# A change to a kernel

A Trainium2 kernel in Tile. Each change is traced through the code before it is run; then its result is given, and at the end why.

## The inputs

From the reference program:

~~~python
D_MODEL = 1024
BATCH = 1
SEQ = 1024
DEPTH = 1
DA_HEADS = 8
DA_HEAD_DIM = 64
DA_V_DIM = 2 * DA_HEAD_DIM
DA_QK_WIDTH = 2 * DA_HEADS * DA_HEAD_DIM
DA_WIDTH = DA_HEADS * DA_V_DIM
GLA_HEADS = 4
GLA_K_DIM = 128
GLA_V_DIM = 256
GLA_QK_WIDTH = GLA_HEADS * GLA_K_DIM
GLA_WIDTH = GLA_HEADS * GLA_V_DIM
GLA_GATE_RANK = 16
GLA_GATE_NORMALIZER = 16.0
GLA_CHUNK = 64
MIX_WIDTH = DA_WIDTH + GLA_WIDTH
Q_BLOCK = 128
NORM_EPS = 1e-6
IN_SPLITS = (DA_QK_WIDTH, DA_QK_WIDTH, DA_WIDTH, DA_WIDTH,
             GLA_QK_WIDTH, GLA_QK_WIDTH, GLA_WIDTH, GLA_WIDTH, GLA_GATE_RANK)
IN_WIDTH = sum(IN_SPLITS)
kernel_name = "hymba_diffattn_gla_sandwich"
_drawn_inputs = setup_inputs
def setup_inputs(seed: int = 0) -> dict:
    key = jax.random.key(seed)
    ks = jax.random.split(key, 14)
    f32 = jnp.float32
    L = DEPTH
    return {
        "x": jax.random.normal(ks[0], (BATCH, SEQ, D_MODEL), f32),
        "pre_norm_g": 1.0 + 0.02 * jax.random.normal(ks[1], (L, D_MODEL), f32),
        "post_norm_g": 1.0 + 0.02 * jax.random.normal(ks[2], (L, D_MODEL), f32),
        "w_in": jax.random.normal(ks[3], (L, D_MODEL, IN_WIDTH), f32) * D_MODEL ** -0.5,
        "w_gk_up": jax.random.normal(ks[4], (L, GLA_GATE_RANK, GLA_QK_WIDTH), f32) * GLA_GATE_RANK ** -0.5,
        "b_gk": 0.01 * jax.random.normal(ks[5], (L, GLA_QK_WIDTH), f32),
        "lambda_q1": 0.1 * jax.random.normal(ks[6], (L, DA_HEAD_DIM), f32),
        "lambda_k1": 0.1 * jax.random.normal(ks[7], (L, DA_HEAD_DIM), f32),
        "lambda_q2": 0.1 * jax.random.normal(ks[8], (L, DA_HEAD_DIM), f32),
        "lambda_k2": 0.1 * jax.random.normal(ks[9], (L, DA_HEAD_DIM), f32),
        "attn_subln_g": 1.0 + 0.02 * jax.random.normal(ks[10], (L, DA_V_DIM), f32),
        "gla_norm_g": 1.0 + 0.02 * jax.random.normal(ks[11], (L, GLA_V_DIM), f32),
        "w_out": jax.random.normal(ks[12], (L, MIX_WIDTH, D_MODEL), f32) * MIX_WIDTH ** -0.5,
    }
def setup_inputs(seed=0):
    import zlib
    import numpy as np
    out = dict(_drawn_inputs(seed))
    spreads = {}
    factors = {'post_norm_g': 3.944,
     'b_gk': 8.0,
     'lambda_q1': 4.685,
     'lambda_k2': 8.0,
     'attn_subln_g': 5.6,
     'gla_norm_g': 5.111}
    for name, (base, spread) in spreads.items():
        noise = np.random.default_rng([zlib.crc32(name.encode()), seed]).standard_normal(out[name].shape)
        drawn = base * np.exp(spread * noise) if base else spread * noise
        out[name] = __import__('jax').numpy.asarray(drawn.astype(out[name].dtype))
    for name, factor in factors.items():
        out[name] = (out[name] * factor).astype(out[name].dtype)
    return out
~~~

## The kernel

This version passes the check below. Parts that the changes do not touch are left out, as marked.

~~~python
from contextlib import ExitStack, nullcontext
import concourse.bass as bass
import concourse.tile as tile
from concourse import mybir
from concourse.masks import make_identity
from concourse._compat import with_exitstack
F32 = mybir.dt.float32
F32R = mybir.dt.float32r
AF = mybir.ActivationFunctionType
ALU = mybir.AluOpType
PSUM = bass.MemoryType.PSUM
P = 128
S = 1024
D = 1024
NT = S // P
KT = D // P
HB = 4
DA_HEADS = 8
GLA_HEADS = 4
EPS = 1e-6
BIG = 1e30
LAM_INIT = 0.2
QA, KA, VA, GA, QB, KB, VB, GB, GKL = 0, 1024, 2048, 3072, 4096, 4608, 5120, 6144, 7168
GK_RANK = 16
QSCALE = 128.0 ** -0.5
# ... lines 26 to 43 left out
):
    nc = tc.nc
    act, dve, pool, pe, sp = nc.scalar, nc.vector, nc.gpsimd, nc.tensor, nc.sync
    def fp(t):
        return t.bitcast(F32)
    def cols(half):
        return slice(half * 512, half * 512 + 512)
    const = ctx.enter_context(tc.tile_pool(name="const", bufs=1))
    pre_g = const.tile([P, KT], F32, name="pre_g")
    ident = const.tile([P, P], F32, name="ident")
    make_identity(nc, ident)
    eps_t = const.tile([P, 1], F32, name="eps_t")
    pool.memset(eps_t, EPS)
    ones = const.tile([P, P], F32R, name="ones")
    pool.memset(fp(ones), 1.0)
    NZ = 512
    maskt = const.tile([P, NZ + P], F32, name="maskt")
# ... lines 61 to 65 left out
    dsteps = [const.tile([P, NT], F32, name=f"dstep{g}") for g in range(GLA_HEADS)]
    bgk = const.tile([P, GLA_HEADS], F32, name="bgk")
    sub_g = const.tile([P, 1], F32, name="sub_g")
    gla_g = const.tile([P, 2], F32, name="gla_g")
    lam = const.tile([P, 1], F32, name="lam")
    lams = const.tile([P, 2], F32, name="lams")
# ... lines 72 to 84 left out
    psum = ctx.enter_context(tc.tile_pool(name="psum", bufs=1, space=PSUM))
    def bank(i, shape, name):
        return psum.tile(shape, F32, tag=f"b{i}", name=name)
    free = list(range(8))
    def take_bank(shape, name):
        i = free.pop(0)
        return bank(i, shape, name), i
    def mm(*a, **k):
        tc.keep_in_program_order(pe.matmul(*a, **k))
    def tr(dst, src):
        tc.keep_in_program_order(pe.transpose(dst, src, ident))
    edge = ctx.enter_context(tc.tile_pool(name="edge", bufs=1, side="right"))
    pool.memset(edge.tile([P, 120], F32, name="edge"), 0.0)
    hw = ctx.enter_context(tc.tile_pool(name="hw", bufs=1, side="right", reuse_waits="tile"))
    hpool_cm = tc.tile_pool(name="hpool", bufs=1, side="right")
    hpool = hpool_cm.__enter__()
    H = {}
    def block(n):
        if n not in H:
            pool_h, pieces = (hpool, 1) if n in ("s3", "s4") else (hw, 2)
            H[n] = [
                [
                    pool_h.tile(
# ... lines 108 to 114 left out
    def at(part, j):
        per = HB // len(part)
        return part[j // per][:, j % per]
    for n in ("h11", "h12"):
        block(n)
    kp = ctx.enter_context(tc.tile_pool(name="kp", bufs=1))
    ap_cm = tc.tile_pool(name="ap", bufs=1)
    ap = ap_cm.__enter__()
    def t2k(tag, bufs, name, dt=F32, shape=(P, 512)):
        return ap.tile(list(shape), dt, tag=tag, name=name, bufs=bufs)
    def t_c(name, dt=F32):
        return t2k("c", 4, name, dt)
    def t_st(name, dt=F32):
        return t2k("st", 4, name, dt)
# ... lines 129 to 133 left out
    for h in (0, 4):
        pairs += [("VA", h, VA + h * P), ("VA", h + 2, VA + h * P + 256)]
        pairs += [(n, h + 2, c + h * P + 256) for n, c in (("KA", KA), ("QA", QA)) if not h]
        pairs += [(n, 4, c + 512) for n, c in (("KA", KA), ("QA", QA)) if h]
    pairs += [("GA", g, GA + g * P) for g in range(0, DA_HEADS, 2)]
    pairs += [("KA", 6, KA + 768), ("QA", 6, QA + 768)]
    def wide(p):
        return pairs[p][0] in ("VA", "VB")
    raws = {}
    def load_raw(p, halves=(0, 1)):
        if p >= len(pairs):
            return
        c0 = pairs[p][2]
        for kh in halves:
            if kh not in raws.setdefault(p, {}):
                r = ap.tile([P, HB, 256], F32, tag="raw", name="w_raw", bufs=4)
                rows = slice(kh * 512, kh * 512 + 512)
                sp.dma_start(r, w_in[0, rows, c0 : c0 + 256].rearrange("(k p) c -> p k c", p=P))
                raws[p][kh] = r
    EARLY = 5
    order = [(0, 1), (1, 1), (0, 2), (1, 2), (2, 1), (3, 1), (2, 2), (3, 2), (4, 1), (4, 2)]
    n_early = len(order)
    y, z = len(pairs) - 2, len(pairs) - 1
    groups = []
    for p in range(y):
        if wide(p) and p % 2:
            groups[-1].append(p)
        else:
            groups.append([p])
    for prev, group in zip([[]] + groups, groups):
        for n in (1, 2, 5, 6, 4, 7):
            if (group[0], n) not in order[:n_early]:
                order += [(p, n) for p in group]
            if n == (7 - len(group) if group[0] < EARLY else 2):
                order += [(p, 3) for p in prev]
    i = order.index((1, 4))
    order[i : i + 2] = order[i + 1], order[i]
    order += [(y, 1), (y, 2), (y - 1, 3), (y, 5), (z, 1), (z, 2), (z, 5), (y, 6), (z, 6), (y, 4)]
    order += [(y, 7), (z, 4), (z, 7), (y, 3), (z, 3)]
    LEAD = 8
    ws, ws_wide, early = {}, {}, {}
    def load_early(p):
        c0 = pairs[p][2]
        if wide(p):
            early[p] = [kp.tile([P, HB, 256], F32, tag=f"ks{i}", name="w_early") for i in range(2)]
        else:
            r = kp.tile([P, 2, HB, P], F32, tag="ks0", name="w_early")
            early[p] = [r[:, 0], r[:, 1]]
        for kh, r in enumerate(early[p]):
            rows = slice(kh * 512, kh * 512 + 512)
            n = 256 if wide(p) else P
            sp.dma_start(r, w_in[0, rows, c0 : c0 + n].rearrange("(k p) c -> p k c", p=P))
    def prepare(i):
        if i >= len(order) or i in ws:
            return
        if i < 4:
            act_ins, dve_ins = normed[0][:2]
            with tc.issue_after(act_ins.ins), tc.issue_after(dve_ins.ins):
                make_weights(i)
        else:
            make_weights(i)
    def fetch_raw(p, n, i):
        if not wide(p):
            load_raw(p)
            if i >= n_early:
                load_raw(p + 1)
        elif p >= 4 or p == 0:
            load_raw(p)
            if p and n == 1:
                load_raw(p + 1)
            if n == 4:
                load_raw(p + 2, (0,))
                if p == 0:
                    load_raw(3, (0,))
            elif n == 7:
                if p == 0:
                    load_raw(3, (1,))
                else:
                    load_raw(p + 2, (1,))
        else:
            if n == 5:
                load_raw(2, (1,))
            elif n == 4:
                load_raw(4, (0,))
            elif n == 7:
                load_raw(4, (1,))
    def make_weights(i):
        p, n = order[i]
        if wide(p) and p % 2:
            ws[i] = ws_wide[p - 1, n]
            return
        if p in early and n < 3:
            src = early[p][n - 1]
        else:
            fetch_raw(p, n, i)
            if wide(p):
                (b11, b21), (b12, b22) = ([raws[q].get(kh) for kh in range(2)] for q in (p, p + 1))
            else:
                top, bot = raws[p][0], raws[p][1]
                b11, b12 = top[:, :, :P], top[:, :, P:]
                b21, b22 = bot[:, :, :P], bot[:, :, P:]
            def sub(dst, a, b):
                dve.tensor_tensor(dst, a, b, ALU.subtract)
                return dst
            if n == 5:
                src = sub(b11, b12, b11)
            elif n == 6:
                src = sub(b11, b22, b11)
            elif n == 4:
                src = sub(b21, b21, b11)
            elif n == 7:
                src = sub(b12, b22, b12)
            else:
                src = {1: b11, 2: b21, 3: b22}[n]
        if wide(p):
            w = [ap.tile([P, HB, 256], F32R, tag="ring", name="w", bufs=NRING) for _ in range(2)]
            ws_wide[p, n] = w
        else:
            w2 = ap.tile([P, 2, HB, P], F32R, tag="ring", name="w", bufs=NRING)
            w = [w2[:, 0], w2[:, 1]]
        act.copy(w[0], src)
        dve.tensor_tensor(w[1], src, fp(w[0]), ALU.subtract)
        ws[i] = w
    LEFT = {1: "h11", 2: "h12", 3: "s4", 4: "h22", 5: "s1", 6: "s2", 7: "s3"}
    NRING = 5
    def multiply(i, ps, start):
        p, n = order[i]
        hi, lo = H[LEFT[n]]
        w = ws.pop(i)
        if not wide(p):
            for j, (a, b) in enumerate(((0, hi), (1, hi), (0, lo))):
                for k in range(HB):
                    mm(
                        ps, w[a][:, k, :], at(b, k),
                        start=(start and j == 0 and k == 0), stop=(j == 2 and k == HB - 1),
                        skip_group_check=not start,
                    )
            return
        for j, (a, b) in enumerate(((0, hi), (1, hi), (0, lo))):
            for k in range(HB):
                for t in range(2):
                    c = (p % 2 * 2 + t) * P
                    mm(
                        ps[:, t * 256 : t * 256 + 256], at(b, k)[:, c : c + P], w[a][:, k, :],
                        start=(start and j == 0 and k == 0 and t == 0),
                        stop=(j == 2 and k == HB - 1), skip_group_check=True,
                    )
    decs = {}
    def take(kind, n, half, unit, c):
        cs = cols(half)
        if kind in ("QA", "KA"):
            h = n + unit
            ending = made[0] > len(order) - LEAD
            if ending and order[made[0] - 1][1] == 7:
                raw = ap.tile([P, 2, 512], F32R, tag="raw", name="qk_st", bufs=4)
                hi, lo = raw[:, 0], raw[:, 1]
            else:
                hi, lo = t_st("qk_hi", F32R), c.bitcast(F32R)
            scale = -0.125 if kind == "QA" else 1.0
            act.activation(hi, c, AF.Copy, scale=scale)
            dve.scalar_tensor_tensor(lo, c, scale, fp(hi), ALU.mult, ALU.subtract)
            d = qk_d["q" if kind == "QA" else "k"][h]
            for t, src in enumerate((hi, lo)):
                for m in range(2):
                    ins = sp.dma_start(d[m, t, :, cs], fp(src)[64 * m : 64 * m + 64])
                    if ending:
                        tc.keep_in_program_order(ins)
        elif kind in ("GA", "GB"):
            g = t_st("g")
            act.activation(g, c, AF.Exp, scale=-1.0)
            act.activation(g, g, AF.Ln, bias=1.0)
            act.activation(g, g, AF.Exp, scale=-1.0)
            dve.tensor_tensor(c, c, g, ALU.mult)
            d = g_d[n + unit] if kind == "GA" else gg_d[n][unit]
            sp.dma_start(d[:, cs], c)
        elif kind == "QB":
            g = n + unit
            e_q, _ = decs[g]
            qd = t_st("gqd")
            dve.scalar_tensor_tensor(c, c, QSCALE, e_q[:, cs], ALU.mult, ALU.mult)
            dve.tensor_tensor(
                qd.rearrange("p (n i) -> p n i", i=P),
                c.rearrange("p (n i) -> p n i", i=P),
                dsteps[g][:, half * 4 : half * 4 + 4].unsqueeze(2).to_broadcast([P, 4, P]),
                ALU.mult,
            )
            for t, src in enumerate((c, qd)):
                sp.dma_start(gq_d[g][t, :, cs], src)
        else:
            g = n + unit
            dve.tensor_tensor(c, c, decs[g][1][:, cs], ALU.mult)
            sp.dma_start(gq_d[g][2, :, cs], c)
    def take_values(p, half, unit, p0, p1):
        kind, n, _ = pairs[p - p % 2]
        tiles = slice(half * 4 + p % 2 * 2, half * 4 + p % 2 * 2 + 2)
        p0, p1 = (t.rearrange("p (n u c) -> p u n c", u=2, c=P) for t in (p0, p1))
        if kind == "VB":
            st = t_st("gv_st").rearrange("p (u n c) -> p u n c", u=2, c=P)
            dve.tensor_tensor(st, p0, p1, ALU.add)
            for u in range(2):
                sp.dma_start(gv_d[n + unit][u, :, tiles, :], st[:, u])
        else:
            c, hi = t_c("c"), t_st("v_hi", F32R)
            c, hi, lo = (
                t.rearrange("p (u n c) -> p u n c", u=2, c=P) for t in (c, hi, c.bitcast(F32R))
            )
            dve.tensor_tensor(c, p0, p1, ALU.add)
            act.copy(hi, c)
            dve.tensor_tensor(lo, c, fp(hi), ALU.subtract)
            for t, src in enumerate((hi, lo)):
                for u in range(2):
                    sp.dma_start(v_d[n + 2 * unit + u][t, :, tiles, :], fp(src[:, u]))
    sums = {}
    def step(i):
        p, n = order[i]
        kind, m, _ = pairs[p]
        def snap(k, ps):
            other = k == "s3" and (wide(p) or p >= len(pairs) - 2)
            b[k] = t_c("s") if other else t2k("s", 4, "s")
            act.copy(b[k], ps)
        b = sums.setdefault(p, {})
        name = {1: "x", 2: "y", 5: "z", 6: "x", 4: "y", 7: "x", 3: "z"}[n]
        if n in (1, 2, 4, 5):
            b[name], b["i" + name] = take_bank([P, 512], name)
        ps = b[name]
        multiply(i, ps, n not in (6, 7, 3))
        def done(half, unit, p0, p1):
            if wide(p):
                return take_values(p, half, unit, p0, p1)
            c = t_c("c")
            dve.tensor_tensor(c, p0, p1, ALU.add)
            take(kind, m, half, unit, c)
        if n == 1:
            snap("s1", ps)
        elif n == 2:
            done(0, 0, ps, b["s1"])
            free.append(b["iy"])
        elif n == 6:
            snap("s2", ps)
        elif n == 7:
            snap("s3", ps)
            free.append(b["ix"])
            done(1, 1, b["z"], b["s3"])
            done(1, 0, b["y"], b["s3"])
            free.append(b["iy"])
        elif n == 3:
            done(0, 1, ps, b["s2"])
            free.append(b["iz"])
    dec_n = [0]
    def t_dec(name):
        dec_n[0] += 1
        return kp.tile([P, S], F32, tag=("k0", "k1", "q0", "q1")[dec_n[0] % 4], name=name)
    xs, x2 = [], []
    def load_x(st):
        if st < 4:
            if st % 2 == 0:
                tag = ("s3_hi0", "s3_lo0")[st // 2]
                x2.append(hpool.tile([P, 2, D], F32, tag=tag, name="x2"))
            xt = x2[-1][:, st % 2, :]
        else:
            xt = t_dec("xt")
        sp.dma_start(xt, x[0, st * P : (st + 1) * P, :])
        xs.append(xt)
    def scale_x(st, cs, engine=pool):
        x_cs = xs[st][:, cs]
        return engine.tensor_scalar(x_cs, x_cs, norms[st], 1.0, ALU.mult, ALU.mult)
    norms, normed = {}, []
    def norm_x(*sts):
        n = len(sts)
        ssq = const.tile([P, 4, n], F32, tag=f"ssq{sts[0]}", name="ssq", bufs=1)
        for i, st in enumerate(sts):
            junk = hw.tile([P, D], F32, tag=("s2_hi0", "s2_lo0")[st % 2], name="junk")
            ins = act.activation(
                junk, xs[st], AF.Square, scale=D**-0.5, accum_out=ssq[:, 0, i : i + 1]
            )
            if n == 1:
                tc.keep_in_program_order(ins)
        pin = tc.keep_in_program_order if n == 1 else None
        normed[:] = [rstd(nc, ssq[:, :, :n], ssq[:, 0, :n], eps_t, pin)]
        for i, st in enumerate(sts):
# ... lines 414 to 418 left out
    for st in range(4):
        load_x(st)
    sp.dma_start(pre_g, pre_norm_g[0].rearrange("(k p) -> p k", p=P))
    load_raw(0)
    for st in range(4, 8):
        load_x(st)
    load_raw(1)
    load_early(2)
    load_early(4)
    for st in range(4):
        norm_x(st)
    for st in range(4):
        scale_x(st, cols(1))
    def put(ps, k, dst, j):
        hi, lo = dst
        act.activation(at(hi, j), ps, AF.Copy, scale=pre_g[:, k : k + 1])
        dve.scalar_tensor_tensor(
            at(lo, j), ps, pre_g[:, k : k + 1], fp(at(hi, j)), ALU.mult, ALU.subtract
        )
    f1 = [hpool.tile([P, HB, 512], F32, tag=f"s4_{n}0", name=f"f1{n}") for n in ("hi", "lo")]
    def first(h):
        ps = [take_bank([P, 512], "xT") for _ in range(HB)]
# ... lines 441 to 444 left out
        hi, lo = H[("h11", "h12")[h]]
        for j in range(HB):
            put(ps[j][0], h * HB + j, (hi, lo), j)
            if h:
                act.activation(f1[h][:, j], ps[j][0], AF.Copy, scale=pre_g[:, h * HB + j : h * HB + j + 1])
            else:
                pool.tensor_tensor(f1[h][:, j], fp(at(hi, j)), fp(at(lo, j)), ALU.add)
            free.append(ps[j][1])
    def parts(n, j, f):
        hi, lo = block(n)
        act.copy(at(hi, j), f)
        dve.tensor_tensor(at(lo, j), f, fp(at(hi, j)), ALU.subtract)
    def blocks(j):
        pss = []
        for k in (j, j + HB):
            ps, i = take_bank([P, 512], "xT")
            for n in range(4):
                tr(ps[:, n * P : (n + 1) * P], xs[4 + n][:, k * P : (k + 1) * P])
            pss.append(ps)
            free.append(i)
        k = j + HB
        h21 = t_c("h21")
        act.activation(h21, pss[0], AF.Copy, scale=pre_g[:, j : j + 1])
        put(pss[1], k, block("h22"), j)
        s1 = t_c("s1")
        dve.scalar_tensor_tensor(s1, pss[1], pre_g[:, k : k + 1], h21, ALU.mult, ALU.add)
        parts("s1", j, s1)
        h11 = f1[0][:, j]
        dve.tensor_tensor(h21, h11, h21, ALU.subtract)
        dve.tensor_tensor(h11, s1, h11, ALU.subtract)
        parts("s2", j, h11)
        parts("s3", j, h21)
    made = [0]
    fill = []
    wo_todo = [(e % 16, dh) for e in range(8, 24) for dh in range(2)]
    wo_open = []
    def wo_step(n):
        if n in (1, 6) and wo_open:
            e, dh, raw = wo_open.pop()
            hi = t_c("wo_hi", F32R)
            act.copy(hi, raw)
            lo = raw.bitcast(F32R)
            dve.tensor_tensor(lo, raw, fp(hi), ALU.subtract)
            for t, src in enumerate((hi, lo)):
                sp.dma_start(wod[e][t][:, cols(dh)], fp(src))
        if n in (2, 4) and wo_todo:
            e, dh = wo_todo.pop(0)
            raw = ap.tile([P, 512], F32, tag="t4", name="wo_raw", bufs=1)
            sp.dma_start(raw, w_out[0, e * P : (e + 1) * P, cols(dh)])
            wo_open.append((e, dh, raw))
    def go(n):
        for _ in range(n):
            i = made[0]
            if i == len(order):
                return
            made[0] = i + 1
            for a in range(4):
                prepare(i + a)
            step(i)
            if order[i][0] > EARLY and not (wide(order[i][0]) and order[i][0] % 2):
                wo_step(order[i][1])
            if fill and next(fill[0], 0) == 0:
                fill.pop(0)
    prepare(0)
# ... lines 509 to 521 left out
    s4 = [kp.tile([P, 2, 512], F32, tag=f"k{i}", name="s4") for i in range(2)]
    for j in range(HB):
        dve.tensor_tensor(s4[j // 2][:, j % 2], f1[1][:, j], f1[0][:, j], ALU.subtract)
    for j in range(HB):
        parts("s4", j, s4[j // 2][:, j % 2])
    gkl = kp.tile([P, S], F32R, tag="ks0", name="gkl")
    ku = kp.tile([P, 2, 512], F32R, tag="ks1", name="ku")
    up, keep = ku[:, 0], fp(ku)[:, 1]
    def low_rank():
        R = GK_RANK
# ... lines 532 to 535 left out
        wl2 = kp.tile([P, KT + HB, 64], F32R, tag="q0", name="wl2")
# ... lines 537 to 539 left out
        pool.memset(fp(wl2), 0.0)
        dve.tensor_tensor(wd, wl[:, HB:], wl[:, :HB], ALU.subtract)
        for dst, src in ((wl2[:, :KT], wl), (wl2[:, KT:], wd)):
            dve.tensor_copy(dst[:, :, :R], src)
            dve.tensor_tensor(dst[:, :, 32 : 32 + R], src, fp(dst[:, :, :R]), ALU.subtract)
        pool.memset(fp(gkl), 0.0)
        pool.memset(fp(up), 0.0)
        dve.tensor_copy(up[0:R], gk_up)
        dve.tensor_copy(up[32 : 32 + R], gk_up)
        dve.tensor_tensor(up[64 : 64 + R], gk_up, fp(up[0:R]), ALU.subtract)
        dve.tensor_tensor(up[96 : 96 + R], gk_up, fp(up[0:R]), ALU.subtract)
        go(2)
        for half in range(2):
# ... lines 553 to 555 left out
            for part in range(2):
                for o, n in terms:
                    for k in range(HB):
                        mm(
                            ps[:64], wl2[:, o + k, :], at(H[n][part], k),
                            start=(part == 0 and o == 0 and k == 0),
                            stop=(part == 1 and o != 0 and k == HB - 1),
                        )
            free.append(i)
            low = t_c("low")[:R]
            act.copy(low, ps[32 : 32 + R])
            dve.tensor_tensor(low, low, ps[:R], ALU.add)
            dve.tensor_copy(gkl[0:R, cs], low)
            dve.tensor_copy(gkl[64 : 64 + R, cs], low)
            dve.tensor_tensor(gkl[32 : 32 + R, cs], low, fp(gkl[0:R, cs]), ALU.subtract)
            dve.tensor_tensor(gkl[96 : 96 + R, cs], low, fp(gkl[0:R, cs]), ALU.subtract)
            go(1)
    def decay(g):
        b, t = t_dec("b"), t_dec("t")
        for half in range(2):
# ... lines 576 to 578 left out
            act.activation(t[:, cs], ps, AF.Abs, bias=bgk[:, g : g + 1])
            dve.tensor_scalar(b[:, cs], ps, bgk[:, g : g + 1], 0.0, ALU.add, ALU.min)
            free.append(i)
        act.activation(t, t, AF.Exp, scale=-1.0)
        act.activation(t, t, AF.Ln, bias=1.0)
        dve.tensor_tensor(t, b, t, ALU.subtract)
        for half in range(2):
            cs = cols(half)
            dve.tensor_tensor_scan(b[:, cs], keep, t[:, cs], 0.0, ALU.mult, ALU.add)
        b4 = b.rearrange("p (n c i) -> p n c i", c=2, i=64)
        dstep = dsteps[g]
        last = const.tile([P, NT, 2], F32, tag="last", name="last", bufs=2)
        dve.tensor_copy(last, b4[:, :, :, 63])
        dve.tensor_tensor(
            b4[:, :, 0, :], b4[:, :, 0, :],
            last[:, :, 0:1].to_broadcast([P, NT, 64]), ALU.subtract,
        )
        dve.tensor_copy(dstep[:, 0:1], last[:, 0, 0:1])
        dve.tensor_tensor(dstep[:, 1:], last[:, 1:, 0], last[:, :-1, 1], ALU.add)
        act.activation(dstep, dstep, AF.Exp, scale=1.0 / 16)
        act.activation(t, b, AF.Exp, scale=-1.0 / 16)
        act.activation(b, b, AF.Exp, scale=1.0 / 16)
        decs[g] = b, t
    go(6)
    sp.dma_start(bgk, b_gk[0].rearrange("(t p) -> p t", p=P))
# ... lines 604 to 608 left out
    sp.dma_start(sub_g, attn_subln_g[0].rearrange("(p o) -> p o", o=1))
    dve.tensor_scalar(sub_g, sub_g, 1.0 - LAM_INIT, None, ALU.mult)
    sp.dma_start(gla_g, gla_norm_g[0].rearrange("(t p) -> p t", p=P))
    lam4 = t_c("lam4").rearrange("p (a b) -> p a b", b=128)[:, :, :64]
    for i, src in enumerate((lambda_q1, lambda_k1, lambda_q2, lambda_k2)):
        sp.dma_start(lam4[:, i, :], src[0:1, :].to_broadcast([P, 64]))
    for i in range(2):
        dve.tensor_tensor(lam4[:, 2 * i, :], lam4[:, 2 * i, :], lam4[:, 2 * i + 1, :], ALU.mult)
        dve.tensor_reduce(lams[:, i : i + 1], lam4[:, 2 * i, :], mybir.AxisListType.X, ALU.add)
    act.activation(lams, lams, AF.Exp)
    dve.tensor_tensor(lam, lams[:, 0:1], lams[:, 1:2], ALU.subtract)
    dve.tensor_scalar(lam, lam, LAM_INIT, None, ALU.add)
    go(order.index((8, 2)) - made[0])
    go(2)
    decay(2)
# ... lines 624 to 626 left out
    def gla_loads(g, half):
        if g < GLA_HEADS and (g, half) not in loaded:
            cs = cols(half)
            kq = kp.tile([P, 2, 512], F32, tag="q0", name="kq")
            v = kp.tile([P, 2, 4, P], F32, tag="k0", name="gv")
            qd = kp.tile([P, 512], F32, tag="q1", name="gqd")
# ... lines 633 to 639 left out
    def gla(g):
        u = None
        for half in range(2):
            cs = cols(half)
            kq, v, qd = gla_loads(g, half)
            gates = kp.tile([P, 2, 512], F32, tag="ks1", name="gg")
            yield
            o = kp.tile([P, 2, 512], F32, tag="ks0", name="go")
            an = kp.tile([P, 2, 4, P], F32, tag="k1", name="gan")
            a, kn = an[:, 0], an[:, 1]
            pa, ib = take_bank([P, 4, P], "pa")
            for i in range(4):
                c = slice(i * P, i * P + P)
                mm(pa[:, i, :], kq[:, 0, c], kq[:, 1, c], start=True, stop=True)
            free.append(ib)
            act.copy(a, pa)
            pool.affine_select(
                a, a, [[0, 4], [1, P]], ALU.is_ge, 0.0, base=0, channel_multiplier=-1
            )
            pk, ib = take_bank([P, 4, P], "pk")
            for i in range(4):
                tr(pk[:, i, :], kq[:, 0, i * P : i * P + P])
            free.append(ib)
            act.copy(kn, pk)
            for t in range(2):
                sp.dma_start(gates[:, t], gg_d[g][t, :, cs])
# ... lines 666 to 669 left out
            for m in range(2):
# ... lines 671 to 678 left out
                for i in range(min(2, NT - 1 - n)):
                    u1, u = u, ap.tile([P, 256], F32, tag="gu", name="gu", bufs=5)
                    if u1 is None:
                        dve.tensor_copy(u, kv[:, i])
                    else:
                        dve.scalar_tensor_tensor(
                            u, u1, dsteps[g][:, n + i : n + i + 1], kv[:, i], ALU.mult, ALU.add
                        )
                    us.append(u)
                free.append(ib)
            yield
            yield
            for m in range(2):
                po, ib = take_bank([P, 2, 256], "gpo")
                for i in range(2):
                    c = slice((2 * m + i) * P, (2 * m + i + 1) * P)
                    for t in range(2):
                        oc = po[:, t, i * P : (i + 1) * P]
                        mm(
                            oc, v[:, t, 2 * m + i, :], a[:, 2 * m + i, :],
                            start=True, stop=(us[2 * m + i] is None),
                        )
                        if us[2 * m + i] is not None:
                            u_t = us[2 * m + i][:, t * P : (t + 1) * P]
                            mm(oc, u_t, qd[:, c], start=False, stop=True)
                act.copy(o[:, :, m * 256 : m * 256 + 256], po)
                free.append(ib)
            yield
            gla_loads(*((g, 1) if half == 0 else (g + 1, 0)))
            sqs = kp.tile([P, 2, 512], F32, tag="k1", name="sqs")
            for t in range(2):
                act.activation(sqs[:, t], o[:, t], AF.Square)
            sq = t_c("sq")
            dve.tensor_tensor(sq, sqs[:, 0], sqs[:, 1], ALU.add)
            hl = kp.tile([P, 2, 512], F32R, tag="k1", name="sq_hl")
            act.copy(hl[:, 0], sq)
            dve.tensor_tensor(hl[:, 1], sq, fp(hl[:, 0]), ALU.subtract)
            yield
            yield
# ... lines 718 to 721 left out
            r = t_c("r")
            act.activation(r, ms, AF.Ln, bias=eps_t, scale=1.0 / 256)
            free.append(ib)
            act.activation(r, r, AF.Exp, scale=-0.5)
            m_hi = gates.bitcast(F32R)
            for t in range(2):
                dve.scalar_tensor_tensor(
                    o[:, t], o[:, t], gla_g[:, t : t + 1], r, ALU.mult, ALU.mult
                )
                dve.tensor_tensor(o[:, t], o[:, t], gates[:, t], ALU.mult)
                act.copy(m_hi[:, t], o[:, t])
                m_lo = o[:, t].bitcast(F32R)
                dve.tensor_tensor(m_lo, o[:, t], fp(m_hi[:, t]), ALU.subtract)
                for i, src in enumerate((m_hi[:, t], m_lo)):
                    sp.dma_start(
                        mixe[half * 4 : half * 4 + 4, i, :, 2 * g + t, :].rearrange("s p c -> p s c"),
                        fp(src).rearrange("p (s c) -> p s c", c=P),
                    )
            yield
    def chain(*streams):
        for st in streams:
            yield from st
    def load_qk(h, n, half):
        if h % 2 and half == 0 and n != "q":
            t = smps[0].tile([P, 2, 512], F32R, tag=f"{n}0", name=f"{n}0")
        else:
            t = kp.tile([P, 2, 512], F32R, tag=f"{n}{half}", name=f"{n}{half}")
# ... lines 749 to 757 left out
    qk, smps, qk_load = {}, [], []
    go(order.index((12, 5)) - made[0])
    fill.append(chain(*(gla(g) for g in range(GLA_HEADS))))
    go(len(order) - made[0] - LEAD)
    for _ in fill[0] if fill else ():
        pass
# ... lines 764 to 771 left out
    def weights(e):
        i = e % 8
        wo[e] = [
            hw.tile(
                [P, D], F32R, tag=f"{('h11', 'h12', 's1', 'h22')[i // 2]}_{n}{i % 2}", name=f"wo_{n}"
            )
            for n in ("hi", "lo")
        ]
        for t in range(2):
            ins = sp.dma_start(fp(wo[e][t]), wod[e][t])
            if E + 6 <= e < 2 * E:
                tc.keep_in_program_order(ins)
    n_mix = [0]
    def mix_tiles():
        n_mix[0] += 1
        return [
            hw.tile([P, 8, P], F32R, tag=f"s2_{n}{n_mix[0] % 2}", name=f"m_{n}")
            for n in ("hi", "lo")
        ]
    def mix(st):
        part = mix_tiles()
        for t in range(2):
            ins = sp.dma_start(fp(part[t]), mixe[st, t])
            if st < 2:
                tc.keep_in_program_order(ins)
        return part
# ... lines 798 to 804 left out
    go(3)
    assert not wo_todo and not wo_open
    ap_cm.__exit__(None, None, None)
    hpool_cm.__exit__(None, None, None)
    order_b = list(free)
    assert len(order_b) == 8
    SC, TR, PO, Y = order_b[:3], order_b[3:5], order_b[5], order_b[6:]
    def merge(*streams):
        now = [st[0] for st in streams]
        live = [iter(st[3]) for st in streams]
        until = [None] * len(streams)
        while any(live):
            ready = [i for i, it in enumerate(live) if it and (until[i] is None or until[i]())]
            i = min(ready, key=lambda i: now[i])
            now[i] = max(now[i], min(now[k] for k in ready))
            c = next(live[i], None)
            until[i] = None
            if c is None:
                live[i] = None
            elif callable(c):
                until[i] = c
            else:
                begin, end, cost, _ = streams[i]
                now[i] += c * (end - begin) / cost
    smp_cm = tc.tile_pool(name="sm", bufs=1, reuse_waits="tile")
    smp = smp_cm.__enter__()
    smps.append(smp)
    pp = ctx.enter_context(tc.tile_pool(name="pp", bufs=1, side="right", reuse_waits="tile"))
    stored, last_mix = [], {}
    def pin(first, ins):
        if first:
            tc.keep_in_program_order(ins)
    def parts_of(n):
        return [(0, max(n, 256))] if n <= 512 else [(0, 512), (512, max(n, 768))]
    def load_v(h):
        v = [smp.tile([P, NT, P], F32R, tag="v", name=f"v{t}", bufs=4) for t in range(2)]
        for t in range(2):
            with tc.issue_after(qk_load[0]) if h else nullcontext():
                ins = sp.dma_start(fp(v[t]), v_d[h][t])
            if h == 0:
                tc.keep_in_program_order(ins)
        return v
    v_first = load_v(0)
    n_sc, n_tr = [0], [0]
    def sc_bank(name, shape):
        n_sc[0] += 1
        return bank(SC[n_sc[0] % 3], shape, name)
    def tr_bank(name, shape):
        n_tr[0] += 1
        return bank(TR[n_tr[0] % 2], shape, name)
    w, used, scored, opened = {}, set(), [], {}
    def scores(h, qb):
        n = (qb + 1) * P
        qc = slice(qb % 4 * P, qb % 4 * P + P)
        st = const.tile([P, 6], F32, tag="stt", name="stt", bufs=4)
        p0 = pp.tile([P, n], F32, tag=f"p0_{qb}", name="p0", bufs=1 + (qb > 5))
        p1 = smp.tile([P, S], F32, tag="p1", name="p1", bufs=2)
        for m, p in enumerate((p0, p1)):
            q = qk[h, "q", qb // 4][:, m, qc]
            parts = parts_of(n)
            if h == DA_HEADS - 1 and (qb, m) in ((1, 1), (0, 0), (0, 1)):
                parts = [(0, 512)]
            for i, (a, b) in enumerate(parts):
# ... lines 868 to 877 left out
                e = min(b, n)
                last = i == len(parts) - 1
                behind = tc.issue_after(lowest[0]) if (h, qb) == (0, NT - 2) else nullcontext()
                with behind:
                    ins = dve.tensor_tensor_reduce(
                        p[:, a:e], sc[:, : e - a],
                        maskt[:, NZ + P - (e - a) :] if last else maskt[:, : e - a],
                        1.0, 3e38 if i == 0 else st[:, 4 + m : 5 + m], ALU.add, ALU.min,
                        st[:, m : m + 1] if last else st[:, 4 + m : 5 + m],
                    )
# ... lines 888 to 890 left out
                if last:
                    act.activation(
                        p[:, :n], p[:, :n], AF.Exp, bias=st[:, m : m + 1], scale=-1.0,
                        accum_out=st[:, 2 + m : 3 + m],
                    )
# ... lines 896 to 922 left out
    def blocks_of(kt, half):
        return range(max(kt - 4 * half, 0), 4)
    def turn(h, half, kts):
        pt = tr_bank("wtr", [P, 512])
        n = 0
        for kt in kts:
            for i in blocks_of(kt, half):
                tr(pt[:, n : n + P], w[h, 4 * half + i][:, kt * P : (kt + 1) * P])
                n += P
        hi = smp.tile([P, 512], F32R, tag="wt_hi", name="wt_hi", bufs=3)
        lo = smp.tile([P, 512], F32R, tag="wt_lo", name="wt_lo", bufs=3)
        act.copy(hi[:, :n], pt[:, :n])
        dve.tensor_tensor(lo[:, :n], pt[:, :n], fp(hi[:, :n]), ALU.subtract)
        return hi, lo
    def weigh(po, half, kts, v, wt):
        hi, lo = wt
        n = 0
        for kt in kts:
            ns = len(blocks_of(kt, half)) * P
            for i, (a, b) in enumerate(((v[0], hi), (v[1], hi), (v[0], lo))):
                mm(
                    po[:, 512 - ns :], a[:, kt, :], b[:, n : n + ns],
                    start=(kt == 0 and i == 0), stop=(kt >= 4 * half and i == 2),
                    skip_group_check=True,
                )
            n += ns
    def attn_norm(h, half, o):
        if h < DA_HEADS - 1:
            gate = smp.tile([P, 512], F32, tag="gate", name="gate", bufs=2)
        else:
            gate = kp.tile([P, 512], F32, tag=("q1", "k1")[half], name="gate")
        with tc.issue_after(qk_load[0]):
            sp.dma_start(gate, g_d[h][:, cols(half)])
        sq = smp.tile([P, 512], F32, tag="r", name="sq", bufs=1)
        hl = smp.tile([P, 512], F32R, tag="sq_hl", name="sq_hl", bufs=1)
        fold = smp.tile([P, 512], F32, tag="fold", name="fold", bufs=1)
# ... lines 959 to 972 left out
        r = smp.tile([P, 512], F32, tag="r", name="r", bufs=1)
        act.activation(r, ms, AF.Ln, bias=eps_t, scale=1.0 / P)
        act.activation(r, r, AF.Exp, scale=-0.5)
# ... lines 976 to 984 left out
    def all_values():
        AHEAD = 2
# ... lines 987 to 992 left out
        def norm_step():
            while norms_todo:
                c = next(norms_todo[0], None)
                if c is not None:
                    return
                norms_todo.pop(0)
        for i, (h, half, kts) in enumerate(units):
# ... lines 1000 to 1010 left out
            if kts == (0,):
                o = smp.tile([P, 512], F32, tag="o", name="o", bufs=3)
# ... lines 1013 to 1031 left out
    wop = ctx.enter_context(tc.tile_pool(name="wop", bufs=1, side="right", reuse_waits="tile"))
    mix_load = []
    def load_mix(st, e, n, pool_d=None):
        rows = slice(st * P, (st + 1) * P)
        if pool_d:
            raw = pool_d.tile([P, 4, P], F32, tag="m_raw", name="m_raw", bufs=4)
        else:
            raw = wop.tile([P, 4, P], F32, tag="m_raw", name="m_raw", bufs=4)
        mix_load[:] = [sp.dma_start(raw[:, :n, :], md[:, e : e + n, rows]).ins]
        return raw
    def mix_part(st, e, n, raw=None, pool_d=None):
        raw = load_mix(st, e, n, pool_d) if raw is None else raw
        if pool_d:
            hi, lo = (
                pool_d.tile([P, 4, P], F32R, tag=f"m_{p}", name=f"m_{p}", bufs=4) for p in ("hi", "lo")
            )
        else:
            hi, lo = mix_tiles()
        pin(pool_d, act.copy(hi[:, :n, :], raw[:, :n, :]))
        dve.tensor_tensor(lo[:, :n, :], raw[:, :n, :], fp(hi[:, :n, :]), ALU.subtract)
        return hi, lo
    def last_part(st, part):
        src = last_mix[st // 4][:, st % 4 * P : st % 4 * P + P]
        hi, lo = part
        pin(True, act.copy(hi[:, 3, :], src))
        dve.tensor_tensor(lo[:, 3, :], src, fp(hi[:, 3, :]), ALU.subtract)
    def times(ps, part, e0, dh, e, last):
        mh, ml = part
        hi, lo = wo[e]
        for i, (a, b) in enumerate(((mh, hi), (ml, hi), (mh, lo))):
            mm(
                ps, a[:, e - e0, :], b[:, cols(dh)],
                start=(e == e0 and i == 0), stop=(e == last and i == 2),
            )
    def y_bank(st, dh, name):
        return bank(Y[dh], [P, 512], name)
    def y_tile(ps):
        y = smp.tile([P, 512], F32, tag="yst", name="yst", bufs=2)
        act.copy(y, ps)
        return y
    def out_early():
        part = mix0
        ps = [y_bank(0, dh, "ypart") for dh in range(2)]
# ... lines 1075 to 1083 left out
        for st in range(1, NT - 1):
# ... lines 1085 to 1095 left out
        ps = [y_bank(NT - 1, dh, "ypart") for dh in range(2)]
# ... lines 1097 to 1107 left out
        for n, st in enumerate(ENDS):
# ... lines 1109 to 1126 left out
        for n, st in enumerate(ENDS[:2]):
# ... lines 1128 to 1132 left out
        for st in ENDS[:2]:
# ... lines 1134 to 1141 left out
    def sums_of(n):
        if n not in sums_so_far:
            yp = sums_so_far[n] = kp.tile([P, 2, 512], F32, tag=("k0", "ks0", "q0")[n], name="yp")
            for dh in range(2):
                sp.dma_start(yp[:, dh], yd[ENDS[n]][dh])
        return sums_so_far[n]
    def mix_pair(n):
        hi, lo = (t.rearrange("p (a b) c -> p a b c", b=4) for t in mix_tiles())
        for i, st in enumerate(ENDS[n : n + 2]):
            raw = load_mix(st, 4, 3)
            act.copy(hi[:, i, :3], raw[:, :3])
            dve.tensor_tensor(lo[:, i, :3], raw[:, :3], fp(hi[:, i, :3]), ALU.subtract)
            parts_d[st] = hi[:, i], lo[:, i]
    def early_ends():
        for e in range(4, 7):
            last_times(ENDS[2], 0, parts_d[ENDS[2]], e)
        for st in ENDS[:2]:
            last_part(st, parts_d[st])
            for dh in range(2):
                last_times(st, dh, parts_d[st], 7)
        seed(ENDS[2], 1, PO, sums_of(2)[:, 1])
        for st in ENDS[2:4]:
            last_part(st, parts_d[st])
    parts_d, ps_d = {}, {}
    opened.update(dict.fromkeys(Y))
    LAST, ENDS = 2, [4, 5, 6, 7, 0, 1, 2, 3]
    def open_bank(b):
        if b not in opened:
            opened[b] = bank(b, [P, 512], "yps")
            mm(opened[b], ones, wo[4][0][:, :512], start=True, stop=True)
    def seed(st, dh, b, yp):
        open_bank(b)
        ps = ps_d[st, dh] = opened.pop(b, None) or bank(b, [P, 512], "yps")
        opened[b] = None
        pin(b not in Y, act.copy(ps, yp))
    def last_times(st, dh, part, e):
        mh, ml = part
        hi, lo = wo[e]
        for i, (a, b) in enumerate(((mh, hi), (ml, hi), (mh, lo))):
            mm(
                ps_d[st, dh], a[:, e - 4, :], b[:, cols(dh)],
                start=False, stop=(e == 7 and i == 2), skip_group_check=True,
            )
    T = 8 * 36.0
    LAG, SOON = 34.0, 2.0
# ... lines 1187 to 1196 left out
    fin = ctx.enter_context(tc.tile_pool(name="fin", bufs=3, reuse_waits="tile"))
    post_g = fin.tile([P, D], F32, name="post_g", bufs=1)
# ... lines 1199 to 1201 left out
    def fetch(n):
        if n >= NT:
            return
        st = ENDS[n]
        if n > 3:
            raws_d[n] = load_mix(st, 4, 3, fin)
        if n > 2:
            yps[n] = [fin.tile([P, 512], F32, name="yp", bufs=6) for _ in range(2)]
            for dh in range(2):
                sp.dma_start(yps[n][dh], yd[st][dh])
        if n >= NT - LAST:
            xts[n] = fin.tile([P, D], F32, name="xt", bufs=2)
            sp.dma_start(xts[n], x[0, st * P : st * P + P, :])
    def prime(n):
        if n < 3 or n >= NT:
            return
        st = ENDS[n]
        if n > 3:
            parts_d[st] = mix_part(st, 4, 3, raws_d[n], fin)
            last_part(st, parts_d[st])
        for dh in range(2):
            seed(st, dh, banks[(2 * n + dh) % 8], yps[n][dh])
    def finish(n):
        st = ENDS[n]
        rows = slice(st * P, (st + 1) * P)
        y = fin.tile([P, D], F32, name="y")
        ssq = const.tile([P, 4, 1], F32, tag="end_ssq", name="ssq", bufs=3)
        for dh in range(2):
            for e in range((8, 8, 7 - 3 * dh)[n] if n < 3 else 4, 8):
                last_times(st, dh, parts_d[st], e)
            junk = fin.tile([P, 512], F32, name="junk", bufs=2)
# ... lines 1233 to 1257 left out
    for n in range(NT):
        prime(n + 2)
        fetch(n + 4)
        finish(n)
def rstd(nc, t, s, eps, pin=None):
    pin = pin or (lambda ins: ins)
    pin(nc.scalar.activation(t[:, 1], s, AF.Ln, bias=eps))
    exp = pin(nc.scalar.activation(t[:, 1], t[:, 1], AF.Exp, scale=-0.5))
    half = pin(nc.vector.tensor_scalar(t[:, 2], s, eps, -0.5, ALU.add, ALU.mult))
# ... lines 1267 to 1277 left out
_INS = [
# ... lines 1279 to 1281 left out
_TC = {"schedule_with_timeline_sim": True}
_OUTS = [((1, 1024, 1024), "float32")]
def kernel(**inputs):
# ... lines 1285 to 1291 left out
    for name in _INS:
        a = _np.ascontiguousarray(inputs[name])
        arrays[f"in_{name}_dram"] = a
        args.append(nc.dram_tensor(f"in_{name}_dram", a.shape, _mybir.dt.from_np(a.dtype), kind="ExternalInput").ap())
    for i, (shape, dtype) in enumerate(_OUTS):
        dt = _mybir.dt.from_np(_np.dtype(dtype))
        args.append(nc.dram_tensor(f"out_{i}_dram", shape, dt, kind="ExternalOutput").ap())
# ... lines 1299 to 1304 left out
~~~

## The check

Each version is built for the chip and then run in the instruction-level simulator with its race detector on. The run must end, and the outputs must be finite and agree with the reference within bounds. A version can fail by a data race, a semaphore race, a deadlock, NaN or inf, wrong values, a read of memory that it has not written, or a refusal by the build. The simulator fills memory that was never written with NaN and refuses most reads of bytes that still belong to an earlier tile. Tile gives a tile its slot at its first write; tiles of one tag take their slots in the order in which the code first writes them, while other ready work may be reordered; a deadlock over slots is found when the kernel is built.

## Change 1, to the kernel above

~~~diff
--- before.py
+++ after.py
@@ -160,16 +160,13 @@
             groups[-1].append(p)
         else:
             groups.append([p])
-    for prev, group in zip([[]] + groups, groups):
-        for n in (1, 2, 5, 6, 4, 7):
-            if (group[0], n) not in order[:n_early]:
-                order += [(p, n) for p in group]
-            if n == (7 - len(group) if group[0] < EARLY else 2):
-                order += [(p, 3) for p in prev]
-    i = order.index((1, 4))
-    order[i : i + 2] = order[i + 1], order[i]
-    order += [(y, 1), (y, 2), (y - 1, 3), (y, 5), (z, 1), (z, 2), (z, 5), (y, 6), (z, 6), (y, 4)]
-    order += [(y, 7), (z, 4), (z, 7), (y, 3), (z, 3)]
+    for group, after in zip(groups, groups[1:] + [[]]):
+        for n in (1, 2, 5, 6, 7, 4, 3):
+            order += [(p, n) for p in group if (p, n) not in order]
+            if n == 7 and len(group) == 1 and after:
+                order += [(p, 1) for p in after[:1]]
+    order += [(y, 1), (y, 2), (y, 5), (z, 1), (z, 2), (z, 5), (y, 6), (z, 6), (y, 7)]
+    order += [(z, 7), (y, 4), (z, 4), (y, 3), (z, 3)]
     LEAD = 8
     ws, ws_wide, early = {}, {}, {}
     def load_early(p):
@@ -195,27 +192,25 @@
     def fetch_raw(p, n, i):
         if not wide(p):
             load_raw(p)
-            if i >= n_early:
+            if i >= n_early and n > 1:
                 load_raw(p + 1)
         elif p >= 4 or p == 0:
             load_raw(p)
             if p and n == 1:
                 load_raw(p + 1)
-            if n == 4:
+            if n == 7:
                 load_raw(p + 2, (0,))
+            elif n == 4:
                 if p == 0:
-                    load_raw(3, (0,))
-            elif n == 7:
-                if p == 0:
-                    load_raw(3, (1,))
+                    load_raw(3)
                 else:
                     load_raw(p + 2, (1,))
         else:
             if n == 5:
                 load_raw(2, (1,))
+            elif n == 7:
+                load_raw(4, (0,))
             elif n == 4:
-                load_raw(4, (0,))
-            elif n == 7:
                 load_raw(4, (1,))
     def make_weights(i):
         p, n = order[i]
@@ -279,19 +274,19 @@
                         stop=(j == 2 and k == HB - 1), skip_group_check=True,
                     )
     decs = {}
-    def take(kind, n, half, unit, c):
+    def take(kind, n, half, unit, src, c):
         cs = cols(half)
         if kind in ("QA", "KA"):
             h = n + unit
             ending = made[0] > len(order) - LEAD
-            if ending and order[made[0] - 1][1] == 7:
+            if ending and order[made[0] - 1][1] in (7, 4):
                 raw = ap.tile([P, 2, 512], F32R, tag="raw", name="qk_st", bufs=4)
                 hi, lo = raw[:, 0], raw[:, 1]
             else:
                 hi, lo = t_st("qk_hi", F32R), c.bitcast(F32R)
             scale = -0.125 if kind == "QA" else 1.0
-            act.activation(hi, c, AF.Copy, scale=scale)
-            dve.scalar_tensor_tensor(lo, c, scale, fp(hi), ALU.mult, ALU.subtract)
+            act.activation(hi, src, AF.Copy, scale=scale)
+            dve.scalar_tensor_tensor(lo, src, scale, fp(hi), ALU.mult, ALU.subtract)
             d = qk_d["q" if kind == "QA" else "k"][h]
             for t, src in enumerate((hi, lo)):
                 for m in range(2):
@@ -300,17 +295,17 @@
                         tc.keep_in_program_order(ins)
         elif kind in ("GA", "GB"):
             g = t_st("g")
-            act.activation(g, c, AF.Exp, scale=-1.0)
+            act.activation(g, src, AF.Exp, scale=-1.0)
             act.activation(g, g, AF.Ln, bias=1.0)
             act.activation(g, g, AF.Exp, scale=-1.0)
-            dve.tensor_tensor(c, c, g, ALU.mult)
+            dve.tensor_tensor(c, src, g, ALU.mult)
             d = g_d[n + unit] if kind == "GA" else gg_d[n][unit]
             sp.dma_start(d[:, cs], c)
         elif kind == "QB":
             g = n + unit
             e_q, _ = decs[g]
             qd = t_st("gqd")
-            dve.scalar_tensor_tensor(c, c, QSCALE, e_q[:, cs], ALU.mult, ALU.mult)
+            dve.scalar_tensor_tensor(c, src, QSCALE, e_q[:, cs], ALU.mult, ALU.mult)
             dve.tensor_tensor(
                 qd.rearrange("p (n i) -> p n i", i=P),
                 c.rearrange("p (n i) -> p n i", i=P),
@@ -321,15 +316,20 @@
                 sp.dma_start(gq_d[g][t, :, cs], src)
         else:
             g = n + unit
-            dve.tensor_tensor(c, c, decs[g][1][:, cs], ALU.mult)
+            dve.tensor_tensor(c, src, decs[g][1][:, cs], ALU.mult)
             sp.dma_start(gq_d[g][2, :, cs], c)
-    def take_values(p, half, unit, p0, p1):
+    def take_values(p, half, unit, p0, p1=None):
         kind, n, _ = pairs[p - p % 2]
         tiles = slice(half * 4 + p % 2 * 2, half * 4 + p % 2 * 2 + 2)
-        p0, p1 = (t.rearrange("p (n u c) -> p u n c", u=2, c=P) for t in (p0, p1))
+        p0, p1 = (
+            t if t is None else t.rearrange("p (n u c) -> p u n c", u=2, c=P) for t in (p0, p1)
+        )
         if kind == "VB":
             st = t_st("gv_st").rearrange("p (u n c) -> p u n c", u=2, c=P)
-            dve.tensor_tensor(st, p0, p1, ALU.add)
+            if p1 is None:
+                act.copy(st, p0)
+            else:
+                dve.tensor_tensor(st, p0, p1, ALU.add)
             for u in range(2):
                 sp.dma_start(gv_d[n + unit][u, :, tiles, :], st[:, u])
         else:
@@ -337,9 +337,11 @@
             c, hi, lo = (
                 t.rearrange("p (u n c) -> p u n c", u=2, c=P) for t in (c, hi, c.bitcast(F32R))
             )
-            dve.tensor_tensor(c, p0, p1, ALU.add)
-            act.copy(hi, c)
-            dve.tensor_tensor(lo, c, fp(hi), ALU.subtract)
+            if p1 is not None:
+                dve.tensor_tensor(c, p0, p1, ALU.add)
+                p0 = c
+            act.copy(hi, p0)
+            dve.tensor_tensor(lo, p0, fp(hi), ALU.subtract)
             for t, src in enumerate((hi, lo)):
                 for u in range(2):
                     sp.dma_start(v_d[n + 2 * unit + u][t, :, tiles, :], fp(src[:, u]))
@@ -352,17 +354,19 @@
             b[k] = t_c("s") if other else t2k("s", 4, "s")
             act.copy(b[k], ps)
         b = sums.setdefault(p, {})
-        name = {1: "x", 2: "y", 5: "z", 6: "x", 4: "y", 7: "x", 3: "z"}[n]
-        if n in (1, 2, 4, 5):
+        name = {1: "x", 2: "y", 5: "z", 6: "x", 4: "x", 7: "x", 3: "z"}[n]
+        if n in (1, 2, 5):
             b[name], b["i" + name] = take_bank([P, 512], name)
         ps = b[name]
-        multiply(i, ps, n not in (6, 7, 3))
-        def done(half, unit, p0, p1):
+        multiply(i, ps, n in (1, 2, 5))
+        def done(half, unit, p0, p1=None):
             if wide(p):
                 return take_values(p, half, unit, p0, p1)
             c = t_c("c")
-            dve.tensor_tensor(c, p0, p1, ALU.add)
-            take(kind, m, half, unit, c)
+            if p1 is not None:
+                dve.tensor_tensor(c, p0, p1, ALU.add)
+                p0 = c
+            take(kind, m, half, unit, p0, c)
         if n == 1:
             snap("s1", ps)
         elif n == 2:
@@ -372,10 +376,10 @@
             snap("s2", ps)
         elif n == 7:
             snap("s3", ps)
+            done(1, 1, b["z"], b["s3"])
+        elif n == 4:
+            done(1, 0, ps)
             free.append(b["ix"])
-            done(1, 1, b["z"], b["s3"])
-            done(1, 0, b["y"], b["s3"])
-            free.append(b["iy"])
         elif n == 3:
             done(0, 1, ps, b["s2"])
             free.append(b["iz"])
@@ -479,7 +483,7 @@
     wo_todo = [(e % 16, dh) for e in range(8, 24) for dh in range(2)]
     wo_open = []
     def wo_step(n):
-        if n in (1, 6) and wo_open:
+        if n in (3, 6) and wo_open:
             e, dh, raw = wo_open.pop()
             hi = t_c("wo_hi", F32R)
             act.copy(hi, raw)
@@ -487,7 +491,7 @@
             dve.tensor_tensor(lo, raw, fp(hi), ALU.subtract)
             for t, src in enumerate((hi, lo)):
                 sp.dma_start(wod[e][t][:, cols(dh)], fp(src))
-        if n in (2, 4) and wo_todo:
+        if n in (2, 7) and wo_todo:
             e, dh = wo_todo.pop(0)
             raw = ap.tile([P, 512], F32, tag="t4", name="wo_raw", bufs=1)
             sp.dma_start(raw, w_out[0, e * P : (e + 1) * P, cols(dh)])
~~~

### Trace

1. Hunks in order.
 - The order builder gives 1,2,5,6,7,4,3 per group. A single group places its successor's first product after its own 7. The tail is rebuilt.
 - `fetch_raw` moves raw loads (tag `raw`, 4 slots).
 - `take` gains `src`, which may be PSUM; `qk_st` now serves steps 7 and 4.
 - `take_values` and `done` allow `p1=None`.
 - `step` puts product 4 into bank x, drops the second y bank, and frees x at 4.
 - `wo_step` loads at 2 and 7 and pops at 3 and 6 (tag `t4`, 1 slot).

2. Algebra. Product 5 leaves b12-b11 in b11. Product 6 leaves T2=b22-b12+b11 there. Product 7 overwrites b12 with b22-b12, and product 4 takes b21-T2. Does 7 before 4 disturb it? 7 touches neither b11 nor b21, and 3 needs b22, which is never overwritten. Bank x holds P1, P1+P6, then +P7 (`snap("s3", ps)`), then +P4, the former y+s3. `done(1, 0, ps)` therefore gets the same sum up to rounding.

3. Accumulation bits. `multiply(i, ps, n in (1, 2, 5))` starts only on fresh banks. Product 1 set the bits over the whole of x: narrow with N=512, wide with two 256-column halves after one start. Product 4 without start adds, as the Trainium skill's PSUM page states for set bits. Its matmuls write x after s1, s2 and s3 read it; those are tracked tile accesses.

4. Order indices. Ten initial entries; groups [0,1] and [2,3] add ten each, to 30. Group [4] adds 5,6,7,(5,1),4,3, to 36. Group [5] adds seven, to 43, then 50, then 57, so `(8, 2)` is index 57 (56 before). A wide successor has only `(p,1)` pulled ahead; the comprehension then adds `(p+1,1)`. Nothing repeats. The last group has an empty `after`, so `(y,1)` comes once.

5. Odd wide entries read `ws_wide[p - 1, n]`. `(p,1)` precedes `(p+1,1)` by three places, so the entry exists. Ring of 5: q7 takes 1, p1 takes 2, q4 1, q3 1, then p2 wants 2. Could p2 block `(p+1,1)`? Multiplies q4, q3 and (p+1,1) use weights already made and release slots without p2.

6. Raw slots, first wide group. Raws 0 and 1 fill all 4. 7 is the last reader of b12, and raw 2 half 0 replaces it. 4 ends b11 and b21, and `load_raw(3)` takes both. 3 ends b22, and `(2,5)` loads half 1 there. `(2,5)` needs 2:0 and 3:0, both loaded; `(2,4)` needs 2:1, loaded. Then `(2,7)` loads 4:0 and `(2,4)` loads 4:1.

7. Raw slots, narrow. `(4,5)` loads raw 5 into slots ended by `(2,4)` and `(2,3)`. `(5,1)` sits between `(4,7)` and `(4,4)` and reads raw 5 only; the new `n > 1` keeps it from asking for raw 6. Narrow q before wide p: `(p,1)` asks for raws p+1, which wait on `(q,4)` and `(q,3)`; neither reads p+1, so no cycle. From wide to narrow r, 7 and 4 load the two halves before `(r,1)`, or for the early pair 4 before `(4,5)`.

8. Banks. In the early part x0..x4 are live, plus z0 and z1: 7 of 8. Product 4 takes none, so the old eighth is not needed. y is freed at 2, x at 4, z at 3, once each, so `len(order_b) == 8` holds.

9. New operands. VectorE reads `src` in PSUM with an SBUF second input (`g`, `e_q`, `decs`, `hi`), one PSUM tensor each. ScalarE may read PSUM. `act.copy(st, p0)` has matching `p u n c` shapes. `lo` is `c.bitcast`, written without reading `c`. The loops that rebind `src` come after its last use. At y4 and z4 the new `c` is never written or read, so it needs no slot by the stated rule.

10. `wo_step`. Per pair the order is load at 2, pop at 6, load at 7, pop at 3. The tail has y2 and z2 before any pop; with one `t4` slot and a LIFO pop that would deadlock if work remained. Count: widths total 7168/256 = 28 pairs. Above 5 there are 22, less two odd VA pairs, so 20 counted. 32 items at two per pair need 16. The list is empty four pairs before the end, and `(23,3)` pops the last. This closes.

11. Tail. The last eight are y6,z6,y7,z7,y4,z4,y3,z3. `qk_st` is made four times. y7's can take y top after w(y,4) is made, z7's z top after w(z,4), y4's y bottom after w(y,3), z4's z bottom after w(z,3). Ring slots for those weights come from multiplies of z5, y6, z6 and y7, independent of `qk_st`. No cycle.

12. The old last `go(3)` was z7,y3,z3, which read only s3 and s4 in hpool. The new one is z4,y3,z3, and z4 reads `h22` in hw. `weights(e)` reuses the `h22` tags with pinned DMAs for e from E+6. Where it is called before `go(3)` is left out. If it is, that DMA waits for z4's matmuls. Those need w(z,4), already prepared, bank x and the PE order; none waits for an SP instruction behind the DMA. A cycle would need one of them to wait for the DMA or for an SP instruction behind it, which no printed line shows.

13. Decay. `decay(2)` reuses the tiles of decay 0. Its call now follows 59 steps, after `(7,4)` and `(7,3)`, so pair 7's reads are past. All of pair 11 precedes `(12, 5)`, so gla's kp tiles come after. The placement of the other decays is left out and not guessed at. The first ten entries are unchanged, so the early ks0/ks1 users stay put.

14. Sum slots. Tag `s` holds at most q's s2 and s3 plus the next s1: three of four. s3 is now read only once, at step 7, a shorter life.

15. Weighing: algebra, banks, raws, ring and the `t4` count all close. The riskiest new access is z4's read of `h22` beside the pinned reload; it closes because `multiply` there takes weights already prepared in `ws` and nothing it needs waits for an SP instruction behind the DMA, with a remaining doubt about a build-time deadlock. The forecast is a pass.

Verdict before the run: it passes the check (chance of passing: 70 in 100).

### Result

The version passed the check.

## Why change 1 passed

A near version deadlocked:

~~~text
DeadlockException: Deadlock detected!
Tile wo_raw_1984 (needed by I-1985, InstDMACopy from kernel.py::497) is waiting for a slot of tag 't4' of pool 'ap' (bufs=1); all of that tag's slots are held by wo_raw_1938.
Tile w_2141 (needed by I-2142, InstTensorCopy from kernel.py::249) is waiting for a slot of tag 'ring' of pool 'ap' (bufs=5); all of that tag's slots are held by w_2025, w_2050, w_2074, w_2095, w_2115.
Tile w_raw_2230 (needed by I-2231, InstDMACopy from kernel.py::151) is waiting for a slot of tag 'raw' of pool 'ap' (bufs=4); all of that tag's slots are held by w_raw_1896, w_raw_2046, w_raw_2048, w_raw_2228.
[cut]
~~~

From that version to this one:

~~~diff
--- before.py
+++ after.py
@@ -484,5 +484,5 @@
     wo_open = []
     def wo_step(n):
-        if n in (1, 6) and wo_open:
+        if n in (3, 6) and wo_open:
             e, dh, raw = wo_open.pop()
             hi = t_c("wo_hi", F32R)
@@ -492,5 +492,5 @@
             for t, src in enumerate((hi, lo)):
                 sp.dma_start(wod[e][t][:, cols(dh)], fp(src))
-        if n in (2, 4) and wo_todo:
+        if n in (2, 7) and wo_todo:
             e, dh = wo_todo.pop(0)
             raw = ap.tile([P, 512], F32, tag="t4", name="wo_raw", bufs=1)
~~~

The place most easily broken is `wo_raw`, tag `t4` with `bufs=1`. The order now puts `order += [(p, 1) for p in after[:1]]` between a narrow pair's 7 and its 4.

The near version pops at `n in (1, 6)` and loads at `n in (2, 4)`. For the first counted narrow pair the next pair's 1 comes first and finds nothing open. Then q's 4 loads, 3 does nothing, and the next 2 loads again. The next pop takes the newer entry, `wo_open.pop()`, whose DMA waits for the slot of the older one. The older one's readers are emitted only by a later pop.

That is the message: `wo_raw_1984` waits for `t4`, held by `wo_raw_1938`. The `ring` and `raw` lines are likely the same stall backing up; the cut message does not show the links.

Here `if n in (3, 6) and wo_open:` and `if n in (2, 7) and wo_todo:` give load 2, pop 6, load 7, pop 3 in every counted pair. The pulled 1 touches neither. The tail's two neighbouring 2s find `wo_todo` empty.

The deciding rule, from the code and the message: with one slot and this LIFO `wo_open.pop()`, where each pop first writes a `wo_hi` tile of the same tag `c` and tiles of one tag are first written in code order, an entry must be popped before the next is loaded. The former order kept 4 before the next pair's 1, which protected the old numbers.

On a chip. No chip run of this version is shown, and a pass in the simulator leaves that open.

The trace in hindsight. The forecast was right. Step 10 decided it: load 2, pop 6, load 7, pop 3, and LIFO plus one slot named as a deadlock if two loads met. It recounts: 28 pairs, 20 counted, 32 items, 16 pairs, the last popped by `(23,3)`. It did not say that the pulled product 1 is what made the old pop at 1 unsafe.



Step 12 rested on left-out lines: whether `weights(e)` is called before `go(3)`. The pass settles its doubt about a build deadlock between `z4`'s read of `h22` and the reload. Step 13 left the hidden decay calls open; the pass settles those for the checker. The pair indices in steps 4, 10 and 13 also lean on a partly hidden `pairs` list.

To carry over. When a change reorders a schedule whose step numbers also trigger loads and releases of a one-slot tag, write out the load and release sequence across the boundary between two neighbouring items, pulled-ahead steps included, and check that every load is released before the next.
